# Phase 1 re-ordered: neighbouring weight pairs overlapped, fold steps moved, first-block square sums accumulated in SBUF

A Trainium2 kernel in Tile, reviewed for correctness before it was run.

## The reference

~~~python
import jax, jax.numpy as jnp
from jax import lax
import numpy as np
D_MODEL = 1024
BATCH = 1
SEQ = 512
DEPTH = 1
DEC_BATCH = 1
DEC_SEQ = 2048
PAST_LEN = 128
N_HEADS = 16
N_KV_HEADS = 4
HEAD_DIM = 64
ATTN_WIDTH = N_HEADS * HEAD_DIM
KV_WIDTH = N_KV_HEADS * HEAD_DIM
WINDOW = 128
BLOCK = 128
ROPE_THETA = 10000.0
POOL_WIDTH = D_MODEL
POOL_WINDOWS = (2, 4, 8, 16)
N_POOL_GROUPS = 4
POOL_GROUP = POOL_WIDTH // N_POOL_GROUPS
N_BRANCHES = 2
RMS_EPS = 1e-6
NEG_INF = -1e30
IN_WIDTH = 2 * POOL_WIDTH + 2 * ATTN_WIDTH + 2 * KV_WIDTH + N_BRANCHES * D_MODEL
kernel_name = "hybrid_pool_swa_gated_encoder"
def rmsnorm(x, g):
    xf = x.astype(jnp.float32)
    y = xf * lax.rsqrt(jnp.mean(xf * xf, axis=-1, keepdims=True) + RMS_EPS) * g.astype(jnp.float32)
    return y.astype(x.dtype)
def rope(x, pos):
    half = HEAD_DIM // 2
    inv = ROPE_THETA ** (-jnp.arange(half, dtype=jnp.float32) / half)
    ang = pos.astype(jnp.float32)[:, None] * inv[None, :]
    cos = jnp.cos(ang)[None, :, None, :]
    sin = jnp.sin(ang)[None, :, None, :]
    xf = x.astype(jnp.float32)
    x1, x2 = xf[..., :half], xf[..., half:]
    out = jnp.concatenate([x1 * cos - x2 * sin, x2 * cos + x1 * sin], axis=-1)
    return out.astype(x.dtype)
def multiscale_pool(u):
    B, S, _ = u.shape
    uf = u.astype(jnp.float32).reshape(B, S, N_POOL_GROUPS, POOL_GROUP)
    c = jnp.concatenate([jnp.zeros((B, 1, N_POOL_GROUPS, POOL_GROUP), jnp.float32),
                         jnp.cumsum(uf, axis=1)], axis=1)
    t = jnp.arange(S)
    outs = []
    for g, w in enumerate(POOL_WINDOWS):
        lo = jnp.clip(t - w // 2, 0, S)
        hi = jnp.clip(t - w // 2 + w, 0, S)
        cg = c[:, :, g]
        mean = (cg[:, hi] - cg[:, lo]) / (hi - lo).astype(jnp.float32)[None, :, None]
        outs.append(mean)
    return jnp.stack(outs, axis=2) - uf
def windowed_attention(q, k, v, sink):
    B, S = q.shape[0], q.shape[1]
    nb = S // BLOCK
    G = N_HEADS // N_KV_HEADS
    span = BLOCK + 2 * WINDOW
    qg = jnp.moveaxis(q.reshape(B, nb, BLOCK, N_KV_HEADS, G, HEAD_DIM), 1, 0)
    pad = ((0, 0), (WINDOW, WINDOW), (0, 0), (0, 0))
    kp = jnp.pad(k, pad)
    vp = jnp.pad(v, pad)
    rel = jnp.arange(BLOCK)[:, None] - (jnp.arange(span)[None, :] - WINDOW)
    band = jnp.abs(rel) <= WINDOW
    scale = HEAD_DIM ** -0.5
    sink_b = sink.astype(jnp.float32).reshape(1, N_KV_HEADS, G, 1, 1)
    def one_block(args):
        qb, i = args
        start = i * BLOCK
        kb = lax.dynamic_slice_in_dim(kp, start, span, axis=1)
        vb = lax.dynamic_slice_in_dim(vp, start, span, axis=1)
        kpos = start - WINDOW + jnp.arange(span)
        valid = band & ((kpos >= 0) & (kpos < S))[None, :]
        s = jnp.einsum('bqhgd,bkhd->bhgqk', qb, kb).astype(jnp.float32) * scale
        s = jnp.where(valid, s, NEG_INF)
        logits = jnp.concatenate([s, jnp.broadcast_to(sink_b, s.shape[:-1] + (1,))], axis=-1)
        p = jax.nn.softmax(logits, axis=-1)[..., :span]
        return jnp.einsum('bhgqk,bkhd->bqhgd', p.astype(vb.dtype), vb)
    o = lax.map(one_block, (qg, jnp.arange(nb)))
    return jnp.moveaxis(o, 0, 1).reshape(B, S, ATTN_WIDTH)
def encoder_layer(x, norm_pre, w_in, w_pool_group, pool_scale, w_pool_proj,
                  attn_sink, w_attn_proj, w_out, norm_post):
    B, S, _ = x.shape
    h = rmsnorm(x, norm_pre)
    z = h @ w_in
    cuts = np.cumsum([POOL_WIDTH, POOL_WIDTH, ATTN_WIDTH, KV_WIDTH, KV_WIDTH, ATTN_WIDTH]).tolist()
    pool_u, pool_g, q, k, v, attn_g, merge = jnp.split(z, cuts, axis=-1)
    pooled = multiscale_pool(pool_u).astype(x.dtype)
    pb = jnp.einsum('bsgc,gcd->bsgd', pooled, w_pool_group).reshape(B, S, POOL_WIDTH)
    pb = pb * pool_scale * jax.nn.silu(pool_g)
    pos = jnp.arange(S)
    q = rope(q.reshape(B, S, N_HEADS, HEAD_DIM), pos)
    k = rope(k.reshape(B, S, N_KV_HEADS, HEAD_DIM), pos)
    v = v.reshape(B, S, N_KV_HEADS, HEAD_DIM)
    ab = windowed_attention(q, k, v, attn_sink) * jax.nn.silu(attn_g)
    gates = jax.nn.sigmoid(merge.astype(jnp.float32)).astype(x.dtype)
    gate_pool, gate_attn = gates[..., :D_MODEL], gates[..., D_MODEL:]
    m = gate_pool * (pb @ w_pool_proj) + gate_attn * (ab @ w_attn_proj)
    out = m @ w_out
    return x + rmsnorm(out, norm_post)
def setup_inputs(seed: int = 0) -> dict:
    key = jax.random.key(seed)
    ks = jax.random.split(key, 12)
    f32 = jnp.float32
    nrm = lambda k, shape, s: jax.random.normal(k, shape, f32) * s
    return {
        "x_prompt": nrm(ks[0], (BATCH, SEQ, D_MODEL), 1.0),
        "x_sample": nrm(ks[1], (DEC_BATCH, DEC_SEQ, D_MODEL), 1.0),
        "norm_pre": 1.0 + nrm(ks[2], (DEPTH, D_MODEL), 0.05),
        "w_in": nrm(ks[3], (DEPTH, D_MODEL, IN_WIDTH), D_MODEL ** -0.5),
        "w_pool_group": nrm(ks[4], (DEPTH, N_POOL_GROUPS, POOL_GROUP, POOL_GROUP), POOL_GROUP ** -0.5),
        "pool_scale": 1.0 + nrm(ks[5], (DEPTH, POOL_WIDTH), 0.1),
        "w_pool_proj": nrm(ks[6], (DEPTH, POOL_WIDTH, D_MODEL), POOL_WIDTH ** -0.5),
        "attn_sink": nrm(ks[7], (DEPTH, N_HEADS), 1.0),
        "w_attn_proj": nrm(ks[8], (DEPTH, ATTN_WIDTH, D_MODEL), ATTN_WIDTH ** -0.5),
        "w_out": nrm(ks[9], (DEPTH, D_MODEL, D_MODEL), D_MODEL ** -0.5),
        "norm_post": 1.0 + nrm(ks[10], (DEPTH, D_MODEL), 0.05),
    }
def reference(x_prompt, x_sample, norm_pre, w_in, w_pool_group, pool_scale, w_pool_proj,
              attn_sink, w_attn_proj, w_out, norm_post):
    y_prompt = x_prompt
    y_sample = x_sample
    for l in range(DEPTH):
        y_prompt = encoder_layer(y_prompt, norm_pre[l], w_in[l], w_pool_group[l], pool_scale[l],
                                 w_pool_proj[l], attn_sink[l], w_attn_proj[l], w_out[l], norm_post[l])
        y_sample = encoder_layer(y_sample, norm_pre[l], w_in[l], w_pool_group[l], pool_scale[l],
                                 w_pool_proj[l], attn_sink[l], w_attn_proj[l], w_out[l], norm_post[l])
    return (y_prompt, y_sample)
_drawn_inputs = setup_inputs
def setup_inputs(seed=0):
    import zlib
    import numpy as np
    out = dict(_drawn_inputs(seed))
    spreads = {}
    factors = {'attn_sink': 8.0}
    for name, (base, spread) in spreads.items():
        noise = np.random.default_rng([zlib.crc32(name.encode()), seed]).standard_normal(out[name].shape)
        drawn = base * np.exp(spread * noise) if base else spread * noise
        out[name] = __import__('jax').numpy.asarray(drawn.astype(out[name].dtype))
    for name, factor in factors.items():
        out[name] = (out[name] * factor).astype(out[name].dtype)
    return out
~~~

## The kernel before

This version passed the check below.

Parts that the change does not touch are left out, as marked.

~~~python
from contextlib import ExitStack
import numpy as np
import concourse.bass as bass
import concourse.tile as tile
from concourse import mybir
from concourse._compat import with_exitstack
F32 = mybir.dt.float32
F32R = mybir.dt.float32r
BF16 = mybir.dt.bfloat16
AF = mybir.ActivationFunctionType
ALU = mybir.AluOpType
PSUM = bass.MemoryType.PSUM
DRAM = bass.MemoryType.DRAM
D = 1024
SP, SS = 512, 2048
TOK = SP + SS
NKT = 8
TB = 512
HD = 64
NKV = 4
WIN = 128
NEG = -1e30
EPS = 1e-6
POOLW = (2, 4, 8, 16)
NPAIR = 26
BLOCKS = ((0, 768), (768, 1664), (1664, 2560))
HALF = 448
ORDER = ("M1", "M6", "M2", "M5", "M7", "M3", "M4")
WOP = {"M1": "A11", "M2": "A12", "M3": "S4", "M4": "A22", "M5": "S1", "M6": "S2", "M7": "S3"}
XOP = {"M1": "B11", "M2": "B21", "M3": "B22", "M4": "T4", "M5": "T1", "M6": "T2", "M7": "T3"}
SOPS = ("S2", "S1", "S3", "S4")
XS = ("B11", "T2", "B21", "T1", "T3", "B22", "T4")
NX = 7 * 2 * 4 * HALF
TILES = 7
S_AT, T_AT, V_AT, PERIOD = (0, 1, 3, 5), (3, 5, 8), (9, 11, 13), 12
CUTS = (28, 46, 64)
PUTS0, PUTS = (8, 14, 20, 26, 40, 44, 60, 62), (2, 5, 8, 11, 16, 20, 44, 48)
NW, NZ, NH, NR = 7, 6, 4, 3
@with_exitstack
def encoder(ctx, tc, a, out):
    nc = tc.nc
    V, A, G, T = nc.vector, nc.scalar, nc.gpsimd, nc.tensor
    const = ctx.enter_context(tc.tile_pool(name="const", bufs=1))
    sb = ctx.enter_context(tc.tile_pool(name="sb", bufs=1))
    ps = ctx.enter_context(tc.tile_pool(name="ps", bufs=1, space=PSUM))
    dr = ctx.enter_context(tc.tile_pool(name="dr", bufs=1, space=DRAM))
    PS = {"g": 2, "s": 3, "t": 2, "o": 1}
    def psum(tag):
        return ps.tile([128, 512], F32, tag=tag, bufs=PS[tag], name="ps_" + tag)
    def ztile(dt=F32):
        return sb.tile([128, 1024], dt, tag="z", bufs=NZ, name="z")
    def htile():
        return sb.tile([128, 512], F32, tag="h", bufs=NH, name="h")
    def utile():
        return sb.tile([128, 512], F32, tag="u", bufs=4, name="u")
    def stile():
        return sb.tile([128, 512], F32, tag="s", bufs=2, name="s")
    def rtile():
        return sb.tile([128, 1536], F32, tag="R", bufs=NR, name="R")
    def qtile(dt=F32):
        return sb.tile([128, 2048], dt, tag="Q", bufs=2, name="Q")
    def half_tile():
        return sb.tile([128, 512], F32, tag="A21", bufs=2, name="A21")
    def rope_tile():
        return sb.tile([128, 2, 896], F32, tag="rope", bufs=1, name="rope")
    def row_tile():
        return sb.tile([128, 896], F32, tag="rbc", bufs=1, name="rbc")
    def wtile():
        return sb.tile([128, 2, 512], F32R, tag="w", bufs=NW, name="w")
    def load(shape, src, tag):
        t = const.tile(shape, F32, tag=tag, name=tag)
# ... lines 72 to 77 left out
    def scratch(name, shape, dt=F32):
        return dr.tile(shape, dt, tag=name, bufs=1, name=name)
# ... lines 80 to 82 left out
    arena = const.tile([128, NX], F32R, tag="arena", name="arena")
    def region(off, *shape):
        n = int(np.prod(shape))
        x = arena[:, off:off + n]
        if len(shape) == 2:
            x = x.rearrange("p (a b) -> p a b", a=shape[0])
        return x
    mhalf = const.tile([128, 8], F32, tag="mhalf", name="mhalf")
    V.memset(mhalf, -0.5)
    ones = const.tile([128, 1], F32, tag="ones", name="ones")
    V.memset(ones, 1.0)
    rcol = const.tile([128, TOK // 128], F32, tag="rcol", name="rcol")
    xrow = [scratch(f"t{s}_{k}", [128, 4 * (b - a_)]) if s else None for s, (a_, b) in enumerate(BLOCKS) for k in range(4)]
    n0 = BLOCKS[0][1]
    rawu = [scratch(f"rawu{f}", [128, n0 + 24]) for f in range(8)]
    rawg = [scratch(f"rawg{f}", [128, n0]) for f in range(8)]
    ucarry = const.tile([128, 8, 16], F32, tag="ucarry", name="ucarry")
    gcarry = const.tile([128, 8, 8], F32, tag="gcarry", name="gcarry")
    cst = {"mask": const.tile([128, 384], F32, tag="mask", name="mask")}
    wp = [scratch(f"wpool{f}", [128, 1024]) for f in range(8)]
    swd = [scratch(f"sw{p}", [128, 2048]) for p in range(NPAIR)]
    qd = [scratch(f"q{kv}", [128, 4, TOK]) for kv in range(NKV)]
    kd = scratch("k", [128, NKV, TOK])
# ... lines 106 to 112 left out
    def mm3(o, xs, ys, start, stop, more=False):
        T.matmul(o, lhsT=xs[0], rhs=ys[0], start=start, stop=False, skip_group_check=more)
        T.matmul(o, lhsT=xs[0], rhs=ys[1], start=False, stop=False, skip_group_check=more)
        T.matmul(o, lhsT=xs[1], rhs=ys[0], start=False, stop=stop, skip_group_check=more)
    class Item:
        def __init__(self, make, tiles=1):
            self.make, self.tiles, self.w = make, tiles, None
        def load(self):
            if self.w is None:
                self.w = self.make()
    def run(prog, tiles):
        order = []
        for it, f in prog:
            if it is not None and it not in order[-40:]:
                order.append(it)
        pos = {id(it): i for i, it in enumerate(order)}
        for it, f in prog:
            if it is not None:
                left = tiles
                for x in order[pos[id(it)]:]:
                    left -= x.tiles
                    if left < 0:
                        break
                    x.load()
            f()
    def fold():
        steps = []
        def raw_split(src, n):
            raw = utile() if n < 3 else htile()
            nc.sync.dma_start(raw, src)
            w = wtile()
            hi_lo(w[:, 0, :], w[:, 1, :], raw)
            return w
        for g in range(4):
            for half in range(2):
                hs = slice(half * 512, (half + 1) * 512)
                it = Item(lambda g=g, half=half, hs=hs: [raw_split(x, 2 * g + half) for x in (a["w_pool_group"][g], a["wu_t"][2 * g, :, hs], a["wu_t"][2 * g + 1, :, hs])], 3)
                st = {}
                for i in range(4):
                    def f(it=it, st=st, i=i, g=g, half=half):
                        if i % 2 == 0:
                            st["p"] = psum("t")
                        o = st["p"][:, i % 2 * 256:(i % 2 + 1) * 256]
                        for c in range(2):
                            u = [it.w[1 + c][:, e, i * 128:(i + 1) * 128] for e in range(2)]
                            mm3(o, u, [it.w[0][:, e, c * 256:(c + 1) * 256] for e in range(2)], c == 0, c == 1)
                        if i % 2 == 1:
                            t = htile()
                            A.copy(t, st["p"])
                            tv = t.rearrange("p (r c) -> p r c", r=2)
                            k0 = half * 4 + i - 1
                            for c in range(2):
                                dst = wp[2 * g + c][:, k0 * 128:(k0 + 2) * 128].rearrange("p (r c) -> p r c", r=2)
                                store(dst, tv[:, :, c * 128:(c + 1) * 128])
                    steps.append((it, f))
        return steps
    ssqs = {}
    def first_stats(k, x):
        t0, t1 = BLOCKS[0][0] // 128, BLOCKS[0][1] // 128
        n = t1 - t0
        if k == 0:
            ssqs["p"] = psum("g")
        if k % 2 == 0:
            ssqs["q"] = qtile() if k < 4 else rope_tile().rearrange("p a b -> p (a b)") if k < 6 else row_tile()
        o = k % 2 * 128 * n if k < 6 else 0
        sq = ssqs["q"][:, o:o + 128 * n]
        A.activation(sq, x[:, 0:128 * n], AF.Square)
        for t in range(n):
            T.matmul(ssqs["p"][:, t:t + 1], lhsT=sq[:, t * 128:(t + 1) * 128], rhs=ones, start=k == 0 and t == 0, stop=k == 7, skip_group_check=True)
        if k == 7:
            ssqs[0] = sb.tile([128, 16], F32, tag="ssq", bufs=2, name="ssq")
            V.tensor_copy(ssqs[0][:, 0:n], ssqs["p"][:, 0:n])
    def stats_load(s, ts):
        if s not in ssqs:
            ssqs[s] = sb.tile([128, 16], F32, tag="ssq", bufs=2, name="ssq")
        res = []
        for t in ts:
            for j in range(2):
                res.append((t, j, htile()))
                nc.sync.dma_start(res[-1][2], a["x"][t * 128:(t + 1) * 128, j * 512:(j + 1) * 512])
        return res
    def stats_sum(s, xs):
        t0 = BLOCKS[s][0] // 128
        for t, j, x in xs:
            i = 8 * j + t - t0
            A.activation(x, x, AF.Square, accum_out=ssqs[s][:, i:i + 1])
    rbc = {}
    def rstd(s):
        t0, t1 = BLOCKS[s][0] // 128, BLOCKS[s][1] // 128
        n, ssq = t1 - t0, ssqs[s]
        if s > 0:
            G.tensor_add(ssq[:, 0:n], ssq[:, 0:n], ssq[:, 8:8 + n])
        G.tensor_scalar(ssq[:, 0:n], ssq[:, 0:n], 1.0 / D, EPS, op0=ALU.mult, op1=ALU.add)
        G.tensor_tensor(rcol[:, t0:t1], ssq[:, 0:n], mhalf[:, 0:n], ALU.pow)
    def prep_r(s):
        t0, t1 = BLOCKS[s][0] // 128, BLOCKS[s][1] // 128
        rbc[s] = row_tile()
        for c in range(t0, t1, 4):
            n = min(4, t1 - c)
            p = psum("t")
            for i in range(n):
                T.transpose(p[:, i * 128:(i + 1) * 128], rcol[:, c + i:c + i + 1].to_broadcast([128, 128]), cst["ident"])
            A.copy(rbc[s][:, (c - t0) * 128:(c - t0 + n) * 128], p[:, 0:n * 128])
    def normed(s, k, t):
        W = BLOCKS[s][1] - BLOCKS[s][0]
# ... lines 218 to 225 left out
    X = {r: xop(r) for r in XS}
# ... lines 227 to 229 left out
    def first_operands():
        s = 0
        W = BLOCKS[s][1] - BLOCKS[s][0]
# ... lines 233 to 247 left out
        for k in range(4):
            normed(s, k + 4, h[k + 4])
            t1.append(utile()[:, 0:w])
            t2.append(htile()[:, 0:w])
            V.tensor_sub(t1[k], h[k][:, r], h[k][:, l])
            V.tensor_sub(t2[k], h[k + 4][:, r], t1[k])
# ... lines 254 to 272 left out
    PIECE = {"B11": 0, "B21": 2, "B22": 3, "T1": 4, "T2": 5, "T3": 6, "T4": 7}
    def later_load(s, k, c):
# ... lines 275 to 277 left out
        for j in range(2):
            t = htile()[:, 0:w].rearrange("p (i t) -> p i t", i=2)
            nc.sync.dma_start(t, a["xt"][k + 4 * j, :, a_:b].rearrange("p (i t) -> p i t", i=2)[:, :, c * w // 2:(c + 1) * w // 2])
            res.append(t)
        return res
    def later_form(s, k, c, xs):
        x1, x2 = xs
        W = BLOCKS[s][1] - BLOCKS[s][0]
        w = W // 2
        cs = slice(c * w // 2, (c + 1) * w // 2)
        ta, tb = (htile()[:, 0:w].rearrange("p (i t) -> p i t", i=2) for _ in range(2))
        for x, i in ((x1, k), (x2, k + 4)):
            V.scalar_tensor_tensor(x, x, cst["gpre"][:, i:i + 1], rbc[s][:, 0:W].rearrange("p (i t) -> p i t", i=2)[:, :, cs], ALU.mult, ALU.mult)
# ... lines 291 to 295 left out
        store(row[:, 0, cs], x1[:, 0, :])
        for i, t in enumerate((x2, ta, tb)):
            store(row[:, 2 * i + 2:2 * i + 4, cs], t)
    pieces = {}
    def fetch_operand(s, r):
        w = (BLOCKS[s][1] - BLOCKS[s][0]) // 2
        pieces[r] = []
        for k in range(4):
            t = htile()[:, 0:w]
            nc.sync.dma_start(t, xrow[4 * s + k][:, PIECE[r] * w:(PIECE[r] + 1) * w])
            pieces[r].append(t)
    def put_operand(r):
        for k, t in enumerate(pieces.pop(r)):
            put(r, k, t)
    class Pair:
        def __init__(self, s, n, srcs):
            self.s, self.n, self.srcs = s, n, srcs
            self.R, self.S = None, {}
            self.items = {r: Item(lambda r=r: self.op(WOP[r])) for r in ORDER}
        def raw(self):
            if self.R is not None:
                return
            self.R = rtile()
# ... lines 319 to 324 left out
        def sums(self):
            if self.S:
                return
            q = qtile()
            S = self.S = {n: q[:, i * 512:(i + 1) * 512] for i, n in enumerate(SOPS)}
            if self.s > 0:
# ... lines 331 to 338 left out
        def op(self, n):
            self.raw()
            if n[0] == "S":
                self.sums()
            src = self.S[n] if n[0] == "S" else self.R[:, ("A11", "A12", "A22").index(n) * 512:][:, 0:512]
            w = wtile()
            hi_lo(w[:, 0, :], w[:, 1, :], src)
            return w
    def pair_steps(pair, post, slot):
        s = pair.s
        w = (BLOCKS[s][1] - BLOCKS[s][0]) // 2
        st, steps = {}, []
        tags = {"A": "g", "B": "s", "C": "o" if slot else "s"}
        def add(u, half, acc, t):
            for dst, c in post.dst(u, half):
# ... lines 354 to 406 left out
    class Gate(Post):
        def __init__(self, s, to, fs):
            super().__init__(s)
            self.to, self.fs = to, fs
        def first(self, dst, src):
            A.activation(dst, src, AF.Sigmoid)
# ... lines 413 to 416 left out
        def finish(self):
            for z, f in zip(self.z, self.fs):
                store(self.to[f][:, self.a:self.b], z[:, 0:self.W])
    class Silu(Post):
        def __init__(self, s, fs):
            super().__init__(s)
            self.fs = fs
        def finish(self):
            g = ztile()[:, 0:self.W]
            for z, f in zip(self.z, self.fs):
                z = z[:, 0:self.W]
                A.activation(g, z, AF.Sigmoid)
# ... lines 429 to 431 left out
    def load_rope(s, n):
        a_, b = BLOCKS[s]
        t = rope_tile()
        nc.sync.dma_start(t[:, :, 0:b - a_], a[n][:, :, a_:b])
        rope[0] = t
    class Rope(Post):
# ... lines 438 to 440 left out
        def finish(self):
            W = self.W
# ... lines 443 to 450 left out
            V.tensor_add(x2, x2, x1)
            for c, (y, spare) in enumerate(((t1, t2), (x2, x1))):
                hi, lo = spare.bitcast(F32R), y.bitcast(F32R)
                hi_lo(hi, lo, y)
                for e, z in enumerate((hi, lo)):
                    rows = slice((2 * e + c) * 32, (2 * e + c + 1) * 32)
                    for h in range(4):
                        store(self.to[rows, h, self.a:self.b], z[32 * h:32 * h + 32, :])
    class Values(Post):
        def tr_steps(self):
            steps = []
            n = self.W // 128
            for c in range(0, n, 2):
                def f(c=c):
                    m = min(2, n - c)
                    p = psum("t")
                    for i in range(m):
                        for u in range(2):
                            T.transpose(p[:, i * 256 + u * 128:i * 256 + (u + 1) * 128], self.z[u][:, (c + i) * 128:(c + i + 1) * 128], cst["ident"])
                    src = p.rearrange("p (i h d) -> p i h d", i=2, h=4)
                    for i in range(m):
                        vt = htile().bitcast(F32R).rearrange("p (h d) -> p h d", h=4)
                        hi_lo(vt[:, :, 0:64], vt[:, :, 64:128], src[:, i, :, :])
                        store(vd[:, :, self.a // 128 + c + i, :], vt)
                steps.append(f)
            return steps
    class Pool(Post):
        def __init__(self, s, f):
            super().__init__(s)
            self.f = f
            self.last = self.b == TOK
        def start(self):
            super().start()
            u = self.z[0]
            if self.s == 0:
                V.memset(u[:, 0:16], 0.0)
                V.memset(u[:, 16 + SP:24 + SP], 0.0)
            else:
                V.tensor_copy(u[:, 0:16], ucarry[:, self.f, :])
                V.tensor_copy(self.z[1][:, 0:8], gcarry[:, self.f, :])
            self.n = 16 + self.W + (8 if self.s == 0 or self.last else 0)
            if self.last:
                V.memset(u[:, 16 + self.W:24 + self.W], 0.0)
        def dst(self, u, half):
# ... lines 495 to 497 left out
            cuts = [t0, t0 + self.w]
            if self.s == 0 and t0 < SP < t0 + self.w:
                cuts.insert(1, SP)
            return [(self.z[0][:, c + 16 + (8 if self.s == 0 and c >= SP else 0):][:, 0:d - c], slice(c - t0, d - t0)) for c, d in zip(cuts, cuts[1:])]
        def finish(self):
            f, s, W, n = self.f, self.s, self.W, self.n
            u, g = self.z
            V.tensor_copy(ucarry[:, f, :], u[:, 16 + W + (8 if s == 0 else 0) - 16:16 + W + (8 if s == 0 else 0)])
            if s > 0:
                self.silu()
# ... lines 508 to 510 left out
            sg = sb.tile([128, 8], F32, tag="sg", bufs=2, name="sg")
# ... lines 512 to 522 left out
        def pool(self):
            f, s, W, n = self.f, self.s, self.W, self.n
            u, g = self.z
            m = n - 16
            x = pool_mean(f // 2, u, m, self.t, ztile, [(m - 8, 1)] if self.last else [])
            V.tensor_mul(x[:, 0:m], x[:, 0:m], g[:, 0:m])
            store(pbd[f][:, self.a - 8:self.a - 8 + m], x[:, 0:m])
    def pool_mean(k, u, m, tmp, more, edges):
        w = POOLW[k]
        x, c0, st = u, 8 - w // 2, 1
        while st < w:
            c = m + w - 2 * st
            if len(tmp) < 2 and st > 1:
                tmp.append(more())
            d = tmp[0] if x is not tmp[0] else tmp[1]
            V.tensor_add(d[:, 0:c], x[:, c0:c0 + c], x[:, c0 + st:c0 + st + c])
            x, c0, st = d, 0, 2 * st
        for o, e in edges:
            G.tensor_mul(x[:, o:o + 8], x[:, o:o + 8], cst["edge"][:, k, e, :])
            G.tensor_scalar(x[:, o:o + 8], x[:, o:o + 8], float(w), None, op0=ALU.mult)
        V.scalar_tensor_tensor(x[:, 0:m], x[:, 0:m], 1.0 / w, u[:, 8:8 + m], ALU.mult, ALU.subtract)
        return x
    LATE = (
        (0, 400, 0, 392, [(8, 0)], [(8, 0, 392, 0)]),
        (400, 776, 392, 760, [(112, 1), (128, 0)], [(0, 0, 120, 392), (128, 120, 248, 512)]),
    )
    def late_load(f, j):
        m0, m1, g0, g1 = LATE[j][:4]
        u, g = htile(), htile()
        nc.sync.dma_start(u[:, 0:m1 - m0 + 16], rawu[f][:, m0:m1 + 16])
        nc.sync.dma_start(g[:, 0:g1 - g0], rawg[f][:, g0:g1])
        return u, g
    def late_pool(f, j, ug):
        u, g = ug
        m0, m1, g0, g1, edges, parts = LATE[j]
        tmp = [htile()]
        z, sg = g[:, 0:g1 - g0], tmp[0][:, 0:g1 - g0]
        A.activation(sg, z, AF.Sigmoid)
        V.scalar_tensor_tensor(z, z, cst["pscale"][:, f:f + 1], sg, ALU.mult, ALU.mult)
        x = pool_mean(f // 2, u, m1 - m0, tmp, htile, edges)
        for xo, go, c, t in parts:
            V.tensor_mul(x[:, xo:xo + c], x[:, xo:xo + c], g[:, go:go + c])
            store(pbd[f][:, t:t + c], x[:, xo:xo + c])
    def phase1():
        prog = []
        fs = fold()
        fold0 = fs[0][0], fs[4][0]
        forming = first_operands()
        xs0 = {}
        n0 = BLOCKS[0][1] // 128
        def first():
            cst["ident"] = load([128, 128], a["ident"], "ident")
            cst["gpre"] = load([128, NKT], a["norm_pre"], "gpre")
            next(forming)
            fold0[0].load()
            next(forming)
            rstd(0)
            fold0[1].load()
            pairs[0].raw()
            pairs[1].raw()
        def second():
            prep_r(0)
            next(forming)
        def third():
            next(forming)
        def consts():
            cst["pscale"] = load([128, NKT], a["pool_scale"], "pscale")
            cst["edge"] = load([128, 4, 2, 8], a["edge"], "edge")
        def src(i):
            return [(0, 2048, a["w_h"][i])]
        def psrc(f):
            return [(0, 1024, wp[f]), (1024, 2048, a["w_pg"][f])]
        pairs, posts = [], []
        for s in range(len(BLOCKS)):
            specs = [(0, src(0), Rope(s, kd)), (1, src(1), Values(s))]
            for kv in range(NKV):
                g = {
                    "q": (2 + kv, src(2 + kv), Rope(s, qd[kv])),
                    "ag": (6 + kv, src(6 + kv), Silu(s, (2 * kv, 2 * kv + 1))),
                    "ga": (10 + kv, src(10 + kv), Gate(s, gad, (2 * kv, 2 * kv + 1))),
                    "gp": (14 + kv, src(14 + kv), Gate(s, gpd, (2 * kv, 2 * kv + 1))),
                }
                for j in range(2):
                    g[f"u{j}"] = (18 + 2 * kv + j, psrc(2 * kv + j), Pool(s, 2 * kv + j))
                specs += [g[x] for x in (("q", "ag", "u0", "gp", "u1", "ga") if kv < 3 else ("q", "u0", "ag", "u1", "gp", "ga"))]
            pairs += [Pair(s, n, sr) for n, sr, _ in specs]
            posts += [x for _, _, x in specs]
        def fetch_weights(upto):
            for x in pairs[:upto + 1]:
                x.raw()
            for x in pairs[:upto]:
                if x.s > 0:
                    x.sums()
        def form_next():
            next(forming)
        hooks = {}
        def hook(s, i, j, f):
            hooks.setdefault((s, i, j), []).append(f)
        def beside(s, i, load, form, j=0):
            box = {}
            hook(s, i, j, lambda: box.update(x=load()))
            hook(s, i, j + 3, lambda: form(box["x"]))
        for s in range(len(BLOCKS)):
            hook(s, 1, 6, lambda s=s: load_rope(s, "rope_q"))
            for (i, j), f in zip(((2, 2), (2, 4), (3, 0), (3, 3)), posts[NPAIR * s + 1].tr_steps()):
                hook(s, i, j, f)
            if s + 1 == len(BLOCKS):
                continue
            t0, t1 = BLOCKS[s + 1][0] // 128, BLOCKS[s + 1][1] // 128
            for i, t in zip((4, 5, 6, 7), range(t0, t1, 2)):
                ts = range(t, min(t + 2, t1))
                beside(s, i, lambda s=s, ts=ts: stats_load(s + 1, ts), lambda x, s=s: stats_sum(s + 1, x))
            hook(s, 7, 5, lambda s=s: rstd(s + 1))
            hook(s, 8, 2, lambda s=s: prep_r(s + 1))
            for i, (k, c) in zip((9, 10, 11, 12, 14, 15, 16, 17), [(k, c) for k in range(4) for c in range(2)]):
                beside(s, i, lambda s=s, k=k, c=c: later_load(s + 1, k, c), lambda x, s=s, k=k, c=c: later_form(s + 1, k, c, x))
            hook(s, NPAIR - 3, 6, lambda s=s: fetch_operand(s + 1, XOP[ORDER[0]]))
            for j, r in enumerate(ORDER):
                hook(s, NPAIR - 1, j, lambda r=r: put_operand(XOP[r]))
                if j < 6:
                    hook(s, NPAIR - 1, j, lambda s=s, r=ORDER[j + 1]: fetch_operand(s + 1, XOP[r]))
        for f, (s, i) in enumerate(((1, 13), (1, 18), (1, 19), (1, 20), (1, 21), (1, 22), (2, 4), (2, 5))):
            for j in range(2):
                beside(s, i, lambda f=f, j=j: late_load(f, j), lambda x, f=f, j=j: late_pool(f, j, x), 3 * j)
        for u in range(48):
            beside(2, 6 + u % 18, lambda u=u: split_load(u), lambda x: split_form(*x), u // 18)
        hook(0, 3, 0, lambda: nc.sync.dma_start(cst["mask"], a["mask"]))
        for j in range(5):
            hook(0, 1, j, form_next)
        hook(0, 1, 6, consts)
        prog.append((None, first))
        prog += fs[0:4]
        prog.append((None, second))
        prog += fs[4:8]
        prog.append((None, third))
        prog += fs[8:12]
        fs = fs[12:]
        duos = [[0, 1]] + [[i] for i in range(2, NPAIR - 2)] + [[NPAIR - 2, NPAIR - 1]]
        for s in range(len(BLOCKS)):
            prog.append((None, lambda s=s: load_rope(s, "rope_k")))
            for duo in duos:
                at = [NPAIR * s + i for i in duo]
                steps = [pair_steps(pairs[i], posts[i], j) for j, i in enumerate(at)]
                last = at[-1] + (1 if len(at) == 2 else 2)
                for j in range(7):
                    for x in steps:
                        prog.append(x[j])
                    if j == 0:
                        prog.append((None, lambda last=last: fetch_weights(last)))
                    for i in duo:
                        prog += [(None, f) for f in hooks.get((s, i, j), [])]
                    if j > 0:
                        prog += fs[:4]
                        fs = fs[4:]
        return prog
    def split_load(i):
        key = list(swp)[i]
        h = htile()
        n, u, j = key
        nc.sync.dma_start(h, a[n][u, j] if n == "w_out" else a[n][u, :, j * 512:(j + 1) * 512])
        return h, swp[key]
    def split_form(h, dst):
        t = htile()
        hi, lo = t.bitcast(F32R), h.bitcast(F32R)
        hi_lo(hi, lo, h)
        for e, x in enumerate((hi, lo)):
            store(dst[:, e, :], x)
    SETS = [(region(o, 8, 512), region(o + 4096, 8, 512)) for o in (8192, 0)]
    QT = [region(16384 + i * 2048, 4, 512) for i in range(2)]
    KT = [[region(20480 + i * 1536 + e * 768, 768) for e in range(2)] for i in range(2)]
    VT = [region(23552 + i * 768, 6, 128) for i in range(2)]
    def phase2():
        def constants():
            cst["sink"] = load([128, 16], a["attn_sink"].partition_broadcast(128), "sink")
            cst["nsink"] = const.tile([128, 16], F32, tag="nsink", name="nsink")
            V.tensor_scalar(cst["nsink"], cst["sink"], -1.0, None, op0=ALU.mult)
            cst["gpost"] = [half_tile() for _ in range(2)]
            for j in range(2):
                nc.sync.dma_start(cst["gpost"][j], a["norm_post"][j * 512:(j + 1) * 512].partition_broadcast(128))
        abd = [[scratch(f"ab{n}_{f}", [128, TB]) for f in range(8)] for n in range(5)]
        m1d = [[scratch(f"m1{n}_{f}", [128, TB]) for f in range(8)] for n in range(5)]
        blocks = [("prompt", SP, 0, 0)] + [("sample", SS, t, SP + t) for t in range(0, SS, TB)]
        def weights(key):
            w = wtile()
            move(w, swp[key])
            return w
        def unit(name, u, post, mov, pre):
            st, steps = {}, []
            for half in range(2):
                it = Item(lambda half=half: weights((name, u, half)))
                for i in range(4):
                    def f(it=it, i=i, k=half * 4 + i):
                        if k == 0:
                            st["p"] = psum("g")
                            pre()
                        c = slice(i * 128, (i + 1) * 128)
                        mm3(st["p"], (it.w[:, 0, c], it.w[:, 1, c]), (mov[0][:, k, :], mov[1][:, k, :]), k == 0, k == NKT - 1)
                        if k == NKT - 1:
                            post(st["p"])
                    steps.append((it, f))
            return steps
        def fetch(src, g0):
            t = utile()
            nc.sync.dma_start(t, src[:, g0:g0 + TB])
            return t
        def put_set(n, k, src):
            t = htile()
            nc.sync.dma_start(t, src)
            hi_lo(SETS[n][0][:, k, :], SETS[n][1][:, k, :], t)
        def puts(st, srcs):
            return [lambda k=k: put_set(st, k, srcs(k)) for k in range(NKT)]
        def at(steps, extra, where=None):
            where = where or [len(steps) * i // len(extra) for i in range(len(extra))]
            res = []
            for i, x in enumerate(steps):
                res += [(None, f) for f, j in zip(extra, where) if j == i]
                res.append(x)
            return res
        def pp_puts(n, st):
            return puts(st, lambda k: pbd[k][:, blocks[n][3]:blocks[n][3] + TB])
        def ap_puts(n, st):
            return puts(st, lambda k: abd[n][k])
        def pp(n, st):
            g0 = blocks[n][3]
            steps = []
            for f in range(8):
                x = {}
                def pre(f=f, x=x):
                    x["g"] = fetch(gpd[f], g0)
                def post(p, f=f, x=x):
                    V.tensor_mul(x["g"], x["g"], p)
                    store(m1d[n][f], x["g"])
                steps += unit("w_pp", f, post, SETS[st], pre)
            return steps
        def ap(n, st, mt):
            g0 = blocks[n][3]
            steps = []
            for f in range(8):
                x = {}
                def pre(f=f, x=x):
                    x["g"], x["m"] = fetch(gad[f], g0), fetch(m1d[n][f], 0)
                def post(p, f=f, x=x):
                    V.tensor_mul(x["g"], x["g"], p)
                    V.tensor_add(x["g"], x["g"], x["m"])
                    hi_lo(SETS[mt][0][:, f, :], SETS[mt][1][:, f, :], x["g"])
                steps += unit("w_ap", f, post, SETS[st], pre)
            return steps
        def out_phase(n, mt, tail):
            seq, S, T0, g0 = blocks[n]
            y = out[seq]
            og = {}
            def evac(half, t, acc):
                i = 2 * t + half
                if not og:
                    og["so"] = sb.tile([128, 8], F32, tag="so", bufs=2, name="so")
# ... lines 778 to 780 left out
                elif t == 3:
                    o = row_tile()[:, 0:512]
                else:
                    if t == 0:
                        og["o"] = rope_tile().rearrange("p a b -> p (a b)")
                    o = og["o"][:, t * 512:(t + 1) * 512]
                A.activation(o, acc, AF.Square, accum_out=so[:, i:i + 1])
                V.tensor_mul(o, acc, cst["gpost"][half])
                ss = og.get(("ss", t))
                if half == 0:
                    og[t] = o
                    ss = og["ss", t] = sb.tile([128, 4], F32, tag="ss", bufs=8, name="ss")
# ... lines 793 to 798 left out
                G.tensor_tensor(ss[:, 2:3], ss[:, 1:2], mhalf[:, 0:1], ALU.pow)
                for j, z in enumerate((og[t], o)):
                    c = slice(j * 512, (j + 1) * 512)
                    V.scalar_tensor_tensor(xs[:, c], z, ss[:, 2:3], xs[:, c], ALU.mult, ALU.add)
                    if tail and t == 3:
                        store(y[rows, c], xs[:, c])
                if not (tail and t == 3):
                    store(y[rows, :], xs)
            steps, accs = [], {}
            late_w = {}
            for half in range(2):
                late = half == 1 and tail
                def make(u, half=half, late=late):
                    key = "w_out", half, u
                    if not late:
                        return weights(key)
                    w = SETS[1 - mt]
                    for e in range(2):
                        move(w[e][:, u, :], swp[key][:, e, :])
                    return w
                items = [Item(lambda u=u, make=make: make(u)) for u in range(NKT)]
                lead = 0 if late else NKT - 2
                order = [(u, t) for u in range(lead) for t in range(4)] + [(u, t) for t in range(4) for u in range(lead, NKT)]
                for u, t in order:
                    def f(it=items[u], u=u, t=t, half=half, late=late):
                        if u == 0:
                            accs[t] = psum(("g" if t < 2 else "o" if t < 3 else "s") if half else ("s" if t < 2 else "t"))
                        m = [SETS[mt][e][:, u, t * 128:(t + 1) * 128] for e in range(2)]
                        w = [it.w[e][:, u, :] for e in range(2)] if late else [it.w[:, e, :] for e in range(2)]
                        mm3(accs[t], m, w, u == 0, u == NKT - 1)
                        if u == NKT - 1:
                            evac(half, t, accs[t])
                    steps.append((items[u], f))
            return steps
        kvt = {}
        def fetch_kv(n, kv):
            seq, S, T0, g0 = blocks[n]
            first, last = T0 == 0, T0 + TB == S
            lo, hi = (g0 if first else g0 - 128), (g0 + TB if last else g0 + TB + 128)
            c = hi - lo
            i = (4 * n + kv) % 2
# ... lines 840 to 847 left out
            for j in range(2):
                nc.sync.dma_start(sl[:, j * TB:(j + 1) * TB], sld[2 * kv + j][:, g0:g0 + TB])
            kvt[n, kv] = {"q": q, "kh": kh, "kl": kl, "v": v, "sl": sl, "base": 0 if first else 1}
        def attn_group(n, kv, b):
            seq, S, T0, g0 = blocks[n]
# ... lines 853 to 861 left out
            def scores(h):
                def f():
                    st = kvt[n, kv]
                    mask, sink, nsink = cst["mask"], cst["sink"], cst["nsink"]
                    if h == 0:
                        x["P"] = rtile()
                        for k in ("nm", "l", "e"):
                            x[k] = sb.tile([128, 4], F32, tag=k, bufs=3, name=k)
# ... lines 870 to 873 left out
                    H = 4 * kv + h
                    nm, l, e = x["nm"], x["l"], x["e"]
                    V.tensor_tensor_reduce(s, s, mask[:, kb0 * 128:kb1 * 128], -1.0, nsink[:, H:H + 1], ALU.add, ALU.min, nm[:, h:h + 1])
                    P = x["P"][:, h * 384:(h + 1) * 384]
# ... lines 878 to 931 left out
        def grid(groups):
# ... lines 933 to 943 left out
            return slots
        def mix(steps, slots):
            res, n, done = [], len(slots), 0
            for i, s in enumerate(slots):
# ... lines 948 to 996 left out
def kernel(**inputs):
# ... lines 998 to 1029 left out
    aps = {k: nc.dram_tensor("in_" + k, v.shape, mybir.dt.from_np(v.dtype), kind="ExternalInput").ap() for k, v in arrays.items()}
    outs = {
        "prompt": nc.dram_tensor("out_prompt", (SP, D), F32, kind="ExternalOutput").ap(),
        "sample": nc.dram_tensor("out_sample", (SS, D), F32, kind="ExternalOutput").ap(),
# ... lines 1034 to 1039 left out
~~~

## The change

The change keeps TensorE fed in phase 1 by letting the last three products of one pair interleave with the first three of the next, using a sort key of `2 * j + 7 * i` for the middle pairs. Four of the eight fold items now run ahead of the pair loop, with their weights loaded early, and the other four are placed at pairs 3, 5, 7 and 9. The first block's sums of squares are added on VectorE into one row tile, so that only one short set of ones-matmuls remains at the end. Middle pairs take the "o" bank for their third accumulator so that two pairs in flight fit in PSUM.

~~~diff
--- before.py
+++ after.py
@@ -137,9 +137,9 @@
             f()
     def fold():
         steps = []
         def raw_split(src, n):
-            raw = utile() if n < 3 else htile()
+            raw = (htile, utile)[n % 2]()
             nc.sync.dma_start(raw, src)
             w = wtile()
             hi_lo(w[:, 0, :], w[:, 1, :], raw)
             return w
@@ -170,19 +170,21 @@
     def first_stats(k, x):
         t0, t1 = BLOCKS[0][0] // 128, BLOCKS[0][1] // 128
         n = t1 - t0
         if k == 0:
-            ssqs["p"] = psum("g")
-        if k % 2 == 0:
-            ssqs["q"] = qtile() if k < 4 else rope_tile().rearrange("p a b -> p (a b)") if k < 6 else row_tile()
-        o = k % 2 * 128 * n if k < 6 else 0
-        sq = ssqs["q"][:, o:o + 128 * n]
+            ssqs["a"] = row_tile()[:, 0:128 * n]
+            ssqs["q"] = [qtile() for _ in range(2)]
+        o = k // 2 % 2 * 1024
+        sq = ssqs["q"][k % 2][:, o:o + 128 * n] if k else ssqs["a"]
         A.activation(sq, x[:, 0:128 * n], AF.Square)
-        for t in range(n):
-            T.matmul(ssqs["p"][:, t:t + 1], lhsT=sq[:, t * 128:(t + 1) * 128], rhs=ones, start=k == 0 and t == 0, stop=k == 7, skip_group_check=True)
+        if k:
+            V.tensor_add(ssqs["a"], ssqs["a"], sq)
         if k == 7:
+            p = psum("g")
+            for t in range(n):
+                T.matmul(p[:, t:t + 1], lhsT=ssqs["a"][:, t * 128:(t + 1) * 128], rhs=ones, start=True, stop=True)
             ssqs[0] = sb.tile([128, 16], F32, tag="ssq", bufs=2, name="ssq")
-            V.tensor_copy(ssqs[0][:, 0:n], ssqs["p"][:, 0:n])
+            V.tensor_copy(ssqs[0][:, 0:n], p[:, 0:n])
     def stats_load(s, ts):
         if s not in ssqs:
             ssqs[s] = sb.tile([128, 16], F32, tag="ssq", bufs=2, name="ssq")
         res = []
@@ -565,22 +567,22 @@
             store(pbd[f][:, t:t + c], x[:, xo:xo + c])
     def phase1():
         prog = []
         fs = fold()
-        fold0 = fs[0][0], fs[4][0]
+        fold0 = [fs[4 * k][0] for k in range(4)]
         forming = first_operands()
         xs0 = {}
         n0 = BLOCKS[0][1] // 128
         def first():
             cst["ident"] = load([128, 128], a["ident"], "ident")
             cst["gpre"] = load([128, NKT], a["norm_pre"], "gpre")
             next(forming)
-            fold0[0].load()
+            for k in range(4):
+                fold0[k].load()
+            pairs[0].raw()
+            pairs[1].raw()
             next(forming)
             rstd(0)
-            fold0[1].load()
-            pairs[0].raw()
-            pairs[1].raw()
         def second():
             prep_r(0)
             next(forming)
         def third():
@@ -650,31 +652,29 @@
         for j in range(5):
             hook(0, 1, j, form_next)
         hook(0, 1, 6, consts)
         prog.append((None, first))
-        prog += fs[0:4]
+        prog += fs[0:2]
         prog.append((None, second))
-        prog += fs[4:8]
+        prog += fs[2:16]
         prog.append((None, third))
-        prog += fs[8:12]
-        fs = fs[12:]
-        duos = [[0, 1]] + [[i] for i in range(2, NPAIR - 2)] + [[NPAIR - 2, NPAIR - 1]]
         for s in range(len(BLOCKS)):
             prog.append((None, lambda s=s: load_rope(s, "rope_k")))
-            for duo in duos:
-                at = [NPAIR * s + i for i in duo]
-                steps = [pair_steps(pairs[i], posts[i], j) for j, i in enumerate(at)]
-                last = at[-1] + (1 if len(at) == 2 else 2)
+            seq = []
+            for i in range(NPAIR):
+                edge = i < 2 or i >= NPAIR - 2
+                steps = pair_steps(pairs[NPAIR * s + i], posts[NPAIR * s + i], i % 2 if edge else 1)
                 for j in range(7):
-                    for x in steps:
-                        prog.append(x[j])
-                    if j == 0:
-                        prog.append((None, lambda last=last: fetch_weights(last)))
-                    for i in duo:
-                        prog += [(None, f) for f in hooks.get((s, i, j), [])]
-                    if j > 0:
-                        prog += fs[:4]
-                        fs = fs[4:]
+                    seq.append((2 * j + (i % 2 if i < 2 else 7 * i if not edge else 14 * NPAIR + i % 2), i, j, steps[j]))
+            for _, i, j, x in sorted(seq, key=lambda v: v[0]):
+                prog.append(x)
+                if j == 0 and i not in (0, NPAIR - 2):
+                    last = NPAIR * s + i + (1 if i in (1, NPAIR - 1) else 2)
+                    prog.append((None, lambda last=last: fetch_weights(last)))
+                prog += [(None, f) for f in hooks.get((s, i, j), [])]
+                if s == 0 and j == 2 and i in (3, 5, 7, 9):
+                    k = 16 + 2 * (i - 3)
+                    prog += fs[k:k + 4]
         return prog
     def split_load(i):
         key = list(swp)[i]
         h = htile()
~~~

## The check

The check is the build for the chip, then a run in the instruction-level simulator with its race detector on. The run must end, and the outputs must be finite and agree with the reference within bounds. The ways it can end:

A. it passes
B. a data race: two accesses to the same memory (SBUF, PSUM or DRAM) that nothing orders, a PSUM bank conflict among them
C. a semaphore race: a wait that different increments can meet, or an increment or clear that is not ordered with a wait and can change what the wait sees
D. deadlock or hang: instructions wait on each other for ever, whether the build finds the cycle, the simulator stops, or the run times out
E. NaN or inf turns up in an output or on the way
F. wrong values: finite, but they differ from the reference by more than the check allows
G. a read of memory that was never written or still holds another tile's data, or an access out of bounds
H. the build refuses the kernel: no space, an operand or instruction that the hardware rules do not allow, or a check of the builder such as low-precision accumulation
I. the chip stops the program with an error

## The review, before the run

**Square sums.** `ssqs["a"]` is 768 of 896 columns. The two `qtile()`s are used at offsets 0 and 1024, so each slice fits. The ones-matmuls use `start=True, stop=True` on neighbouring columns of one bank. By the Trainium skill's page "PSUM — Partial Sum Buffer", a starting matmul clears written-bits but not data, so earlier columns survive. `prep_r(0)` takes the single "rbc" slot only after the matmuls have read it. Safe.

**Fold.** `fs[0:2]`, `fs[2:16]` and `k = 16 + 2 * (i - 3)` at i = 3, 5, 7, 9 cover steps 0 to 31 once each. Groups 0 and 1 finish before the loop. Group 2 is done by pair 5 and first read at pair 14 through `fetch_weights(16)`. Group 3 is done by pair 9, before pair 21. No scratch is read unwritten.

**Early fold weights.** Twelve "w" tiles are asked for against `NW` = 7. Tiles 8 to 12 wait for fold 0 and fold 1, whose matmuls need nothing from them. The waiting raws hold two "h" and three "u" slots, which leaves room for the fold's own copy tile. No cycle.

**PSUM.** Pair i runs at keys 7i to 7i+12, so at most two pairs overlap. "g" has 2 banks for the A accumulators and "s" has 3 for B. Pair i+1's fourth product comes at 7i+13, after pair i ends at 7i+12. Part of `pair_steps` is not shown. A C accumulator that opens early would wait on pair i's last products, which do not seem to need it.

**Weights and operands.** At pair i's first step the seven-item window reaches pair i-1's last product, except at pairs 3, 5, 7 and 9 of block 0, where a fold item of three tiles comes first; elsewhere the "R" and "Q" sources of pair i-1 are therefore consumed in code before pair i+2 is fetched. Pairs 24 and 25 keep their alternation, and each `put_operand` still follows both uses.

**Hooks and the "h" tag: the least trustworthy place.** `NH` is 4. The hooks were placed for pairs that do not overlap, but they now follow the sorted steps. `beside(..., 3 * j)` with j = 1 loads at step 3 and forms at step 6 of pair i, which are keys 7i+6 and 7i+12. A `beside` at step 0 of pair i+1 loads at 7i+7 and forms at 7i+13. The two now interleave.

The first case is block s = 1, pairs 13 and 14:

- Key 97: `late_load(0, 1)` takes two tiles, `u, g = htile(), htile()`.
- Key 98: `later_load` for pair 14 takes two more through `t = htile()[:, 0:w]`. All four slots are now held.
- Key 103: `late_pool` does `tmp = [htile()]`, first written by `A.activation(sg, z, AF.Sigmoid)`. This needs a fifth slot.
- Key 104: `later_form` wants `ta, tb`, two more.

`u` and `g` are released only after the arithmetic that uses `tmp`. The two `later_load` tiles are released only after `later_form`, whose `ta` and `tb` come behind `tmp` in the order of first writes. All four holders therefore wait on `tmp`, and `tmp` waits on one of them. Letting other ready work run first does not help, because none of it frees an "h" slot.

The same pattern appears at pairs 18 and 19, with loads at 132 and 133 and forms at 138 and 139, where all the code is visible. It recurs through pair 22 and at block 2, pairs 4 to 6. In the old order step 6 of pair i preceded step 0 of pair i+1, so the peak was four.

The other hooks survive. `stats_load` forms at 7i+6, before the next load at 7i+7. The `split_load` chain peaks at four tiles on its own.

Races are unlikely because dependencies are tracked per tile. The numerics change only in summation order.

A 4%, B 1%, C 1%, D 88%, E 1%, F 2%, G 1%, H 2%, I 0%.
Forecast: D

## The result

The version deadlocked.

~~~text
DeadlockException: Deadlock detected!
Tile h_7036 (needed by I-7037, InstActivation from kernel.py::562) is waiting for a slot of tag 'h' (without tag= or offset=, a tile's tag is its name) of pool 'sb' (bufs=4); all of that tag's slots are held by h_6915, h_6916, h_6942, h_6944.
Tile rope_9250 (needed by I-9251, InstDMACopy from kernel.py::437) is waiting for a slot of tag 'rope' (without tag= or offset=, a tile's tag is its name) of pool 'sb' (bufs=1); all of that tag's slots are held by rope_8974.
Tile Q_9137 (needed by I-9138, InstDMACopy from kernel.py::333) is waiting for a slot of tag 'Q' (without tag= or offset=, a tile's tag is its name) of pool 'sb' (bufs=2); all of that tag's slots are held by Q_8874, Q_8893.
Tile R_9188 (needed by I-9189, InstDMACopy from kernel.py::322) is waiting for a slot of tag 'R' (without tag= or offset=, a tile's tag is its name) of pool 'sb' (bufs=3); all of that tag's slots are held by R_8648, R_8838, R_9012.
Tile w_8994 (needed by I-8995, InstTensorCopy from kernel.py::81) is waiting for a slot of tag 'w' (without tag= or offset=, a tile's tag is its name) of pool 'sb' (bufs=7); all of that tag's slots are held by w_8820, w_8840, w_8876, w_8895, w_8928, w_8947, w_8976.
If the tiles on a line above must be live at the same time, raise bufs= for their tag or give some of them another tag.
  line 1035, in kernel: with _tile.TileContext(nc) as tc:
~~~

## The repair

A later version passed the same check. Against the failing version:

~~~diff
--- before.py
+++ after.py
@@ -29,18 +29,19 @@
 WOP = {"M1": "A11", "M2": "A12", "M3": "S4", "M4": "A22", "M5": "S1", "M6": "S2", "M7": "S3"}
 XOP = {"M1": "B11", "M2": "B21", "M3": "B22", "M4": "T4", "M5": "T1", "M6": "T2", "M7": "T3"}
 SOPS = ("S2", "S1", "S3", "S4")
 XS = ("B11", "T2", "B21", "T1", "T3", "B22", "T4")
 NX = 7 * 2 * 4 * HALF
 TILES = 7
 S_AT, T_AT, V_AT, PERIOD = (0, 1, 3, 5), (3, 5, 8), (9, 11, 13), 12
 CUTS = (28, 46, 64)
 PUTS0, PUTS = (8, 14, 20, 26, 40, 44, 60, 62), (2, 5, 8, 11, 16, 20, 44, 48)
+TASKS = ((40, 164), (36, 164), (36, 176))
 NW, NZ, NH, NR = 7, 6, 4, 3
 @with_exitstack
 def encoder(ctx, tc, a, out):
     nc = tc.nc
     V, A, G, T = nc.vector, nc.scalar, nc.gpsimd, nc.tensor
     const = ctx.enter_context(tc.tile_pool(name="const", bufs=1))
     sb = ctx.enter_context(tc.tile_pool(name="sb", bufs=1))
     ps = ctx.enter_context(tc.tile_pool(name="ps", bufs=1, space=PSUM))
     dr = ctx.enter_context(tc.tile_pool(name="dr", bufs=1, space=DRAM))
@@ -614,64 +615,80 @@
                 x.raw()
             for x in pairs[:upto]:
                 if x.s > 0:
                     x.sums()
         def form_next():
             next(forming)
         hooks = {}
         def hook(s, i, j, f):
             hooks.setdefault((s, i, j), []).append(f)
-        def beside(s, i, load, form, j=0):
+        tasks = [[], [], []]
+        def task(s, load, form):
             box = {}
-            hook(s, i, j, lambda: box.update(x=load()))
-            hook(s, i, j + 3, lambda: form(box["x"]))
+            tasks[s].append((lambda: box.update(x=load()), lambda: form(box["x"])))
         for s in range(len(BLOCKS)):
             hook(s, 1, 6, lambda s=s: load_rope(s, "rope_q"))
             for (i, j), f in zip(((2, 2), (2, 4), (3, 0), (3, 3)), posts[NPAIR * s + 1].tr_steps()):
                 hook(s, i, j, f)
             if s + 1 == len(BLOCKS):
                 continue
             t0, t1 = BLOCKS[s + 1][0] // 128, BLOCKS[s + 1][1] // 128
-            for i, t in zip((4, 5, 6, 7), range(t0, t1, 2)):
+            for t in range(t0, t1, 2):
                 ts = range(t, min(t + 2, t1))
-                beside(s, i, lambda s=s, ts=ts: stats_load(s + 1, ts), lambda x, s=s: stats_sum(s + 1, x))
-            hook(s, 7, 5, lambda s=s: rstd(s + 1))
-            hook(s, 8, 2, lambda s=s: prep_r(s + 1))
-            for i, (k, c) in zip((9, 10, 11, 12, 14, 15, 16, 17), [(k, c) for k in range(4) for c in range(2)]):
-                beside(s, i, lambda s=s, k=k, c=c: later_load(s + 1, k, c), lambda x, s=s, k=k, c=c: later_form(s + 1, k, c, x))
+                def stats(x, s=s, last=t + 2 >= t1):
+                    stats_sum(s + 1, x)
+                    if last:
+                        rstd(s + 1)
+                task(s, lambda s=s, ts=ts: stats_load(s + 1, ts), stats)
+            for k in range(4):
+                for c in range(2):
+                    def form(x, s=s, k=k, c=c):
+                        if k + c == 0:
+                            prep_r(s + 1)
+                        later_form(s + 1, k, c, x)
+                    task(s, lambda s=s, k=k, c=c: later_load(s + 1, k, c), form)
             hook(s, NPAIR - 3, 6, lambda s=s: fetch_operand(s + 1, XOP[ORDER[0]]))
             for j, r in enumerate(ORDER):
                 hook(s, NPAIR - 1, j, lambda r=r: put_operand(XOP[r]))
                 if j < 6:
                     hook(s, NPAIR - 1, j, lambda s=s, r=ORDER[j + 1]: fetch_operand(s + 1, XOP[r]))
-        for f, (s, i) in enumerate(((1, 13), (1, 18), (1, 19), (1, 20), (1, 21), (1, 22), (2, 4), (2, 5))):
+        for f in range(8):
             for j in range(2):
-                beside(s, i, lambda f=f, j=j: late_load(f, j), lambda x, f=f, j=j: late_pool(f, j, x), 3 * j)
-        for u in range(48):
-            beside(2, 6 + u % 18, lambda u=u: split_load(u), lambda x: split_form(*x), u // 18)
+                task(1 if f < 6 else 2, lambda f=f, j=j: late_load(f, j), lambda x, f=f, j=j: late_pool(f, j, x))
+        for u in range(0, 48, 2):
+            task(2, lambda u=u: [split_load(u + i) for i in range(2)], lambda x: [split_form(*y) for y in x])
         hook(0, 3, 0, lambda: nc.sync.dma_start(cst["mask"], a["mask"]))
         for j in range(5):
             hook(0, 1, j, form_next)
         hook(0, 1, 6, consts)
         prog.append((None, first))
         prog += fs[0:2]
         prog.append((None, second))
         prog += fs[2:16]
         prog.append((None, third))
         for s in range(len(BLOCKS)):
             prog.append((None, lambda s=s: load_rope(s, "rope_k")))
             seq = []
             for i in range(NPAIR):
                 edge = i < 2 or i >= NPAIR - 2
                 steps = pair_steps(pairs[NPAIR * s + i], posts[NPAIR * s + i], i % 2 if edge else 1)
                 for j in range(7):
                     seq.append((2 * j + (i % 2 if i < 2 else 7 * i if not edge else 14 * NPAIR + i % 2), i, j, steps[j]))
+            t0, t1 = TASKS[s]
+            n = len(tasks[s])
+            for k, (begin, form) in enumerate(tasks[s]):
+                t = t0 + (t1 - t0) * k / n
+                seq.append((t, None, 0, begin))
+                seq.append((t + (t1 - t0) / n - 0.01, None, 0, form))
             for _, i, j, x in sorted(seq, key=lambda v: v[0]):
+                if i is None:
+                    prog.append((None, x))
+                    continue
                 prog.append(x)
                 if j == 0 and i not in (0, NPAIR - 2):
                     last = NPAIR * s + i + (1 if i in (1, NPAIR - 1) else 2)
                     prog.append((None, lambda last=last: fetch_weights(last)))
                 prog += [(None, f) for f in hooks.get((s, i, j), [])]
                 if s == 0 and j == 2 and i in (3, 5, 7, 9):
                     k = 16 + 2 * (i - 3)
                     prog += fs[k:k + 4]
         return prog
~~~

## Which parts matter

Each of these was run through the same check:

- only the part of the repair at lines 38 to 38 (from `NW, NZ, NH, NR = 7, 6, 4, 3`) of the failing version: deadlocked, as before
- the repair without its part at lines 668 to 669 (from `for _, i, j, x in sorted(seq, key=lambda v: v[0]):`) of the failing version: produced NaN or inf ("NonfiniteError: t1_0_72 has 57344 nan elements, 100%")

## Why

**The fault.** The change sorts the steps of the middle pairs by `2 * j + 7 * i` and appends `hooks.get((s, i, j), [])` after each step. Steps 4 to 6 of pair i now lie between the first steps of pair i+1. The `beside` entries were left as they were: load at step j, form at step j + 3. They had fitted a program that finished pair i before it began pair i+1.

Tag "h" has `NH` = 4 slots. In block s = 1, code order is now:

- Key 97 (pair 13, step 3): `late_load(0, 1)` takes two tiles by `u, g = htile(), htile()`.
- Key 98 (pair 14, step 0): `later_load` takes two more, one per trip of `for j in range(2)`. All four slots are taken.
- Key 103 (pair 13, step 6): `late_pool` makes `tmp = [htile()]`, first written by `A.activation(sg, z, AF.Sigmoid)`.
- Key 104 (pair 14, step 3): `later_form` makes `ta, tb`, also "h" tiles.

The message agrees. Counting back from the diff's line numbers, line 562 of the failing version is that activation. Holders h_6915 and h_6916 are adjacent, like two `htile()` calls on one line. Holders h_6942 and h_6944 are one number apart from adjacent, like a tile, a DMA and a tile. Later loads and late loads meet in this way only at pairs 13 and 14 of block 1: pair 12's `later_form` (key 90) precedes pair 13's first `late_load` (91), pair 17's (125) precedes pair 18's (126), and block 2 has no `later_load`.

The waiter is last of the five in code order. `u` and `g` cannot be released, because the arithmetic after the activation still uses them. The two `later_load` tiles are released only after `later_form`. It needs `ta` and `tb`, which come behind `tmp` in the order of first writes and would find no slot anyway.

The waits on "rope", "Q", "R" and "w" carry higher tile numbers. They look like later work piled up behind this one. The exact chain is not shown, since parts of `pair_steps` are left out.

**The repair.** `task` replaces `beside`. Each load and form pair gets its own window: begin at `t`, form at `t + (t1 - t0) / n - 0.01`, just before the next begin. Two tasks of a block therefore do not overlap in code order. The tasks' own peak is again at most four tiles: four for statistics, two plus two for `later_form`, two plus at most two for `late_pool`, two plus at most two for the splits. The windows end at 164 in blocks 0 and 1, before `fetch_operand` at key 173. This cures the deadlock, since the tasks' own demand fits four slots again; no limit was raised.

Moving `rstd` and `prep_r` into the forms keeps them in order with the tasks; nothing in the message points to them. Loading the splits in twos is regrouping.

**The part runs.**

- `TASKS` alone is never read, and it deadlocked as before.
- Without the part at lines 668 to 669, tasks are collected but apparently never placed. The build then succeeded and the run read NaN: t1_0 is the operand scratch of block 1, k = 0, and 57344 is 128 × 448, one unwritten piece. So the interleaved pairs, the moved fold and the new square sums build without a slot cycle once the side work is absent.

**Not settled.** Review of the code suggests the same clash at pairs 18 to 22 and in block 2; no run isolates those. A larger `NH` was not run, and whether space allows it is not shown.

## On a chip

Nothing reaches a chip: the build stops with `DeadlockException` while the tile context at line 1035 is closed, so there is no program to run. This rests on the tool's message.

## The review in hindsight

The review named the fault and chose the right letter. The deciding step was to turn the sort key into numbers for the hooks as well as for the products: "keys 7i+6 and 7i+12" against "loads at 7i+7 and forms at 7i+13". It then counted four holders against `NH` = 4 at pairs 13 and 14. The predicted waiter is the one reported, `A.activation(sg, z, AF.Sigmoid)`, and the spacing of the holders' numbers fits the predicted `late_load` and `later_load`.

It also closed the escape by asking whether any other ready work could free an "h" slot, and found that `ta` and `tb` lie behind `tmp`. Its clearance of the fold, the square sums and PSUM against a slot cycle is borne out as far as the build goes: without the side work, that build succeeded. No real flaw shows in the part that decided the result.

## What to carry to other kernels

When a change interleaves steps that used to run one after another, list everything keyed to those steps, not just the steps themselves, and write out the new order with real numbers. For each tag, count the tiles taken by a load and not yet consumed, add the temporaries its consumer still needs, and compare the sum with `bufs`. Two jobs that each fill the tag alone can deadlock when their loads and forms interleave; here, giving each its own window from load to form removed the clash without more slots.
